# A change to a kernel

A Trainium2 kernel in raw Bass. Each change is traced through the code before it is run; then its result is given, and at the end why.

## The inputs

From the reference program:

~~~python
D_MODEL = 1024
BATCH = 1
SEQ = 1024
DEPTH = 1
DEC_BATCH = 8
DEC_SEQ = 8
PAST_LEN = 2048
PAGE_SIZE = 128
GLA_HEADS = 4
GLA_DK = 128
GLA_DV = 256
GLA_RANK = 16
GLA_TAU = 16.0
GLA_CHUNK = 64
SWA_HEADS = 16
SWA_KV_HEADS = 2
SWA_GROUP = SWA_HEADS // SWA_KV_HEADS
SWA_HEAD_DIM = 64
WINDOW = 128
SWA_BLOCK = WINDOW
PEER_HEADS = 8
PEER_NKEYS = 128
PEER_N_EXPERTS = PEER_NKEYS * PEER_NKEYS
PEER_QDIM = 256
PEER_HALF = PEER_QDIM // 2
PEER_TOPK = 16
PEER_BLOCK = 256
EPS = 1e-6
GLA_QK = GLA_HEADS * GLA_DK
GLA_V = GLA_HEADS * GLA_DV
SWA_Q = SWA_HEADS * SWA_HEAD_DIM
SWA_KV = SWA_KV_HEADS * SWA_HEAD_DIM
IN_SIZES = (GLA_QK, GLA_QK, GLA_V, GLA_V, GLA_RANK, SWA_Q, SWA_KV, SWA_KV, D_MODEL, D_MODEL)
IN_WIDTH = sum(IN_SIZES)
kernel_name = "gla_swa_sink_peer_hybrid_step"
_drawn_inputs = setup_inputs
def setup_inputs(seed: int = 0) -> dict:
    key = jax.random.key(seed)
    ks = jax.random.split(key, 24)
    f32 = jnp.float32
    nrm = lambda k, shp, s: jax.random.normal(k, shp, f32) * s
    win_buf = min(WINDOW, PAST_LEN)
    return {
        "x_prompt": nrm(ks[0], (BATCH, SEQ, D_MODEL), 1.0),
        "x_sample": nrm(ks[1], (DEC_BATCH, DEC_SEQ, D_MODEL), 1.0),
        "cache_win_k": nrm(ks[2], (DEPTH, DEC_BATCH, win_buf, SWA_KV_HEADS, SWA_HEAD_DIM), 1.0),
        "cache_win_v": nrm(ks[3], (DEPTH, DEC_BATCH, win_buf, SWA_KV_HEADS, SWA_HEAD_DIM), 1.0),
        "state_gla": nrm(ks[4], (DEPTH, DEC_BATCH, GLA_HEADS, GLA_DK, GLA_DV), 1.0),
        "norm_mix": 1.0 + nrm(ks[5], (DEPTH, D_MODEL), 0.02),
        "w_in": nrm(ks[6], (DEPTH, D_MODEL, IN_WIDTH), D_MODEL ** -0.5),
        "gla_w_decay": nrm(ks[7], (DEPTH, GLA_RANK, GLA_QK), GLA_RANK ** -0.5),
        "gla_b_decay": nrm(ks[8], (DEPTH, GLA_QK), 0.1),
        "gla_norm": 1.0 + nrm(ks[9], (DEPTH, GLA_DV), 0.02),
        "swa_sinks": nrm(ks[10], (DEPTH, SWA_HEADS), 0.5),
        "w_branch_a": nrm(ks[11], (DEPTH, GLA_V, D_MODEL), GLA_V ** -0.5),
        "w_branch_b": nrm(ks[12], (DEPTH, SWA_Q, D_MODEL), SWA_Q ** -0.5),
        "w_out": nrm(ks[13], (DEPTH, D_MODEL, D_MODEL), D_MODEL ** -0.5),
        "norm_ffn": 1.0 + nrm(ks[14], (DEPTH, D_MODEL), 0.02),
        "peer_w_q": nrm(ks[15], (DEPTH, D_MODEL, PEER_HEADS * PEER_QDIM), D_MODEL ** -0.5),
        "peer_keys1": nrm(ks[16], (DEPTH, PEER_HEADS, PEER_NKEYS, PEER_HALF), PEER_HALF ** -0.5),
        "peer_keys2": nrm(ks[17], (DEPTH, PEER_HEADS, PEER_NKEYS, PEER_HALF), PEER_HALF ** -0.5),
        "peer_u": nrm(ks[18], (DEPTH, PEER_N_EXPERTS, D_MODEL), D_MODEL ** -0.5),
        "peer_v": nrm(ks[19], (DEPTH, PEER_N_EXPERTS, D_MODEL), PEER_HEADS ** -0.5),
        "norm_final": 1.0 + nrm(ks[20], (D_MODEL,), 0.02),
    }
def setup_inputs(seed=0):
    import zlib
    import numpy as np
    out = dict(_drawn_inputs(seed))
    spreads = {}
    factors = {'gla_norm': 3.549, 'swa_sinks': 8.0, 'norm_final': 8.688, 'norm_ffn': 3.212}
    for name, (base, spread) in spreads.items():
        noise = np.random.default_rng([zlib.crc32(name.encode()), seed]).standard_normal(out[name].shape)
        drawn = base * np.exp(spread * noise) if base else spread * noise
        out[name] = __import__('jax').numpy.asarray(drawn.astype(out[name].dtype))
    for name, factor in factors.items():
        out[name] = (out[name] * factor).astype(out[name].dtype)
    return out
~~~

## The kernel

This version passes the check below. Parts that the changes do not touch are left out, as marked.

~~~python
import math
from contextlib import ExitStack
import concourse.bass as bass
from concourse import mybir
F32 = mybir.dt.float32
F32R = mybir.dt.float32r
U32 = mybir.dt.uint32
ALU = mybir.AluOpType
ACT = mybir.ActivationFunctionType
AX_X = mybir.AxisListType.X
P = 128
D = 1024
KT = D // P
SEQ = 1024
SEQS = 8
STEPS = 8
NSAMP = SEQS * STEPS
TOK = SEQ + NSAMP
TILES = SEQ // P
BANK = 512
GLA_HEADS, DK, DV, RANK = 4, 128, 256, 16
# ... lines 22 to 25 left out
SWA_HEADS, KV_HEADS, HD, WINDOW = 16, 2, 64, 128
GROUP = SWA_HEADS // KV_HEADS
MASKED = -1e30
HEADS, NKEYS, HALF, TOPK = 8, 128, 128, 16
# ... lines 30 to 32 left out
def wait(eng, sem, value):
    if not isinstance(value, int) or value > 0:
        eng.wait_ge(sem, value)
class Chain:
    def __init__(self, eng, sem):
        self.eng, self.sem, self.n = eng, sem, 0
# ... lines 39 to 53 left out
WIDTH = 2 * P
SMALL = RANK + 2 * KV_HEADS * HD
KV = KV_HEADS * HD
# ... lines 57 to 63 stand in the diff
BLOCK = 3 * P
class Span:
    def __init__(self, first, count, before, base, stretch):
        self.first, self.count = first, count
        self.n = count * P
        self.blocks = self.n // BLOCK
        self.index = before.index + 1 if before else 0
        self.item0 = before.item0 + before.items if before else 0
        self.tiles0 = before.tiles0 + before.count if before else 0
        self.blocks0 = before.blocks0 + before.blocks if before else 0
        self.base, self.stretch = base, stretch
        self.chunk_item, x = [0], 12.0
        self.item_x, self.item_us = [], []
# ... lines 77 to 83 left out
        self.decay_x = x + 2.0
        for kind in KINDS:
# ... lines 86 to 90 left out
        self.items = len(self.item_x)
        self.chunk_item.append(self.items)
        self.end_x = x
    def at(self, x):
        return self.base + self.stretch * x
    def end(self):
        return self.at(self.end_x + 4.0)
    def low_items(self):
        return range(self.count + self.blocks, self.count + 2 * self.blocks)
    def items_until(self, kind):
        return self.chunk_item[len(KINDS) - KINDS[::-1].index(kind) + 1]
    def last_item(self, c):
        return self.item0 + self.chunk_item[c + 1] - 1
def merged(*streams):
    waiting = []
    for n, stream in enumerate(streams):
        place = next(stream, None)
        if place is not None:
            waiting.append((place, n, stream))
    while waiting:
        first = min(waiting, key=lambda item: item[:2])
        waiting.remove(first)
        place = next(first[2], None)
        if place is not None:
            waiting.append((max(place, first[0]), first[1], first[2]))
GROUP_TILES = 3
FEED_TILES = ((0,), (1, 2), (3, 4, 5), (6, 7, 8))
# ... lines 118 to 121 left out
MIX_US = 80.0
SAMPLE_US = 150.0
# ... lines 124 to 132 stand in the diff
    U_RING, V_RING = 8, 8
    RING = 3
    BR_PIECES, WO_PIECES, WQ_PIECES = KT, D // WIDTH, HEADS
    PIECES = BR_PIECES + WO_PIECES + WQ_PIECES
    x_dram, u_dram, v_dram, y_dram = i_("x"), i_("u"), i_("v"), o_["y"]
    with ExitStack() as ctx:
        def sb(name, shape, dt=F32):
            return ctx.enter_context(nc.sbuf_tensor(name, shape, dt))
# ... lines 141 to 145 left out
        S = sb("S", [P, GLA_HEADS, DV])
        g_final = sb("e_g_final", [P, D])
        def shared(fill):
            room = Room()
# ... lines 150 to 166 stand in the diff
                r.w, r.wl = [], []
                for part in range(2):
                    with nc.sbuf_tensor(f"{tag}w{part}", [P, KT * SMALL], F32) as raw:
# ... lines 170 to 176 stand in the diff
        top_idx = sb("e_top_idx", [P, 2, TOPK], U32)
        top_idxf = sb("e_top_idxf", [P, 2, TOPK])
# ... lines 179 to 197 left out
        stat = sb("e_stat", [P, 8])
# ... lines 199 to 213 left out
        zw = sb("e_zw", [P, 2, QUAD, 32 * LANE + 31])
        hy = sb("e_hy", [P, D])
        yo = sb("e_yo", [P, D])
        v_ring = sb("e_v_rows", [P, V_RING, D])
        with nc.sbuf_tensor("m_low", [P, HOLD_AT], F32):
# ... lines 219 to 230 stand in the diff
            r.kk = sb("kk", [P, KV_HEADS, 2, P])
            r.vv = sb("vv", [P, 2, KV])
            r.mask = sb("mask", [P, 2, 2 * P])
            r.causal = sb("causal", [P, P])
            r.sinks = sb("sinks", [P, SWA_HEADS])
            r.rel = sb("rel", [P, 2, SUBS, P])
            r.squares = sb("squares", [P, D], mybir.dt.bfloat16)
            r.oa = sb("oa", [P, D])
            r.qt = sb("qt", [P, 2, P])
            r.qb = sb("qb", [P, 2, P])
            r.eb = sb("eb", [P, 2, P])
            r.kp = sb("kp", [P, 2, P])
            r.kpT = sb("kpT", [P, 2, P])
            r.scm = sb("scm", [P, 2, P])
            r.s = sb("s", [P, SWA_HEADS, 2 * P])
            r.m = sb("m", [P, 4, SWA_HEADS])
            r.e_sum = sb("e_sum", [P, SWA_HEADS])
            r.pT = sb("pT", [P, 2, 4, P])
        def sample_fill(r, sb):
            N = NSAMP
            r.q = sb("n_q", [P, GLA_HEADS, N])
            r.k = sb("n_k", [P, GLA_HEADS, N])
            r.b = sb("n_b", [P, GLA_HEADS, N])
            r.v = sb("n_v", [P, D])
            r.gate = sb("n_gate", [P, D])
            r.oa = sb("n_oa", [P, D])
            r.obT = sb("n_obT", [P, KT, N])
            r.stat = sb("n_stat", [P, 4, GLA_HEADS])
# ... lines 259 to 281 left out
            r.pT_new = sb("n_pT_new", [STEPS, SEQS, P])
# ... lines 283 to 288 stand in the diff
            r.gates = sb("f_gates", [P, 2, 2, BLOCK])
            r.xn = sb("f_xn", [P, 2, D])
# ... lines 291 to 297 stand in the diff
        A.oaT, A.obT = M.oaT, M.obT
# ... lines 299 to 327 left out
        m_done = sem("j_m_done")
        staged = sem("j_staged")
        stored = [sem(f"j_stored{s}") for s in range(3)]
        z_done = sem("j_z_done")
# ... lines 332 to 342 stand in the diff
        gate_ready = sem("m_gate_ready")
# ... lines 344 to 351 left out
        rel_ready = sem("m_rel_ready")
        ex_done = sem("m_ex_done")
        kq_ready = sem("m_kq_ready")
        sc_done = sem("m_sc_done")
        kpT_ready = sem("m_kpT_ready")
        scm_ready = sem("m_scm_ready")
        su_done = sem("m_su_done")
# ... lines 359 to 462 left out
        def feed_of(t):
# ... lines 464 to 470 stand in the diff
            if t == 0:
                feed_at[0] = (max(place, early.end()) + 2.0, 0.95)
        feed_at[1] = (max(place, feed_at[0][0] + feed_us(0) * feed_at[0][1]) + 4.0, 1.05)
        place = feed_at[1][0] + (feed_us(1) + 6.0) * feed_at[1][1]
        for g in range(2, FEEDS):
            stretch = (1.05, 1.25)[g - 2]
            spans.append(Span(GROUP_TILES * (g - 1), GROUP_TILES, spans[-1], place, stretch))
            place = spans[-1].end() + 8.0
            for t in MIX_PHASES[g - 1]:
                mix_at[t] = (place, stretch)
                place += MIX_US * stretch
            if g == FEEDS - 1:
                sample_at = (place + 16.0, stretch)
# ... lines 484 to 490 stand in the diff
        def mix(t, x):
            base, stretch = mix_at[t]
            return base + stretch * x
        def sample(x):
            base, stretch = sample_at
            return base + stretch * x
# ... lines 497 to 503 left out
        for g in range(1, FEEDS):
            first = (FEED_TILES[g][0] * HEADS - 2) * TOPK
# ... lines 506 to 508 left out
        def at(t, h=0, k=0.0):
            if t < LAST:
                return at_slot((t * HEADS + h) * TOPK + k)
            if t == LAST:
                return at_slot(LAST * P + (h * (TOPK // 2) + k) * 1.5)
            return at_slot(LAST * P + P * 0.75 + (h * TOPK + k) * 0.5)
# ... lines 515 to 529 left out
        def held(g, kind, i):
            return kind in TOKEN_KINDS and g.first + i < LAST
        def held_by(t, kind):
            span = spans[t // GROUP_TILES]
            return span.item0 + span.items_until(kind)
# ... lines 535 to 540 stand in the diff
            return early_ps if g.index == 0 else late_ps
        def chunk_view(buffer, c):
            width = SMALL if c == 0 else WIDTH
# ... lines 544 to 548 left out
        def project_rows(sp, g, r):
            yield g.at(0.0)
            if g.index:
                after_feed(sp, g.index)
            sp.dma_start(r.g_mix[:, :], i_("g_mix").to_broadcast([P, D])).then_inc(j_consts, 16)
            sp.dma_start(r.w_decay[:, :], i_("w_decay")).then_inc(j_consts, 16)
            sp.dma_start(r.b_decay[:, :], i_("b_decay")).then_inc(j_consts, 16)
            for i in range(g.count):
                yield x_at(g, i - 2) + 4.5
                n = g.tiles0 + i
                wait(sp, j_turned, 2 * (n - 1))
                row = (g.first + i) * P
                sp.dma_start(r.x[:, i % 2, :], x_dram[row:row + P, :]).then_inc(x_in[i % 2], 16)
        def project_weights(sp, g, r):
            for c in range(CHUNKS):
                yield g.at(0.5) if c < 2 else g.at(g.item_x[g.chunk_item[c - 1] - 1] + 4.5)
                q = CHUNKS * g.index + c
                if c < 2 and g.index:
                    after_feed(sp, g.index)
                if c >= 2:
                    sp.wait_ge(m_done, g.last_item(c - 2) + 1)
                if c == 0:
                    sp.dma_start(r.w[q % 2][:, :], i_("w_small").rearrange("p k n -> p (k n)")).then_inc(w_in[q % 2], 16)
                else:
                    sp.dma_start(r.w[q % 2][:, 0:KT * WIDTH], i_("w_big")[c - 1]).then_inc(w_in[q % 2], 16)
        def project_out(sp, g, r):
            def put(n, dst, src):
                item = g.item0 + n
                sp.wait_ge(staged, item + 1)
                sp.dma_start(dst, src).then_inc(stored[item % 3], 16)
            def out_at(n):
                return g.at(g.item_x[n] + g.item_us[n] + 2.0)
            def stage(n, width):
                return r.stage[:, (g.item0 + n) % 3, 0:width]
            n = 0
            for i in range(g.count):
                yield out_at(n)
                row = (g.first + i) * P
                put(n, z_kv[row:row + P, :], stage(n, 2 * KV))
                n += 1
            for b in range(g.blocks):
                yield out_at(n)
                col = g.first * P + b * BLOCK
                put(n, z_kT[:, col:col + BLOCK], stage(n, BLOCK))
                n += 1
            n += g.blocks
            for c, kind in enumerate(KINDS):
                nth = c - KINDS.index(kind)
                if kind in TOKEN_KINDS:
                    col = TOKEN_KINDS[kind] + nth * WIDTH
                    for i in range(g.count):
                        yield out_at(n)
                        row = (g.first + i) * P
                        if not held(g, kind, i):
                            put(n, z_tok[row:row + P, col:col + WIDTH], stage(n, WIDTH))
                        n += 1
                else:
# ... lines 606 to 627 stand in the diff
                yield x_at(g, i) + 0.5
                act.wait_ge(x_in[i % 2], 16 * (x_loads(g, i) + 1))
                act.activation(r.junk[:, :], r.x[:, i % 2, :], ACT.Square, accum_out=r.stat[:, i, 0:1]).then_inc(j_sq, 1)
                yield x_at(g, i) + 1.5
                act.wait_ge(j_rt_in, n + 1)
                act.activation(r.stat[:, i, 2:3], r.stat[:, i, 1:2], ACT.Sqrt).then_inc(j_rt, 1)
# ... lines 634 to 661 left out
        def project_take(act, g, r):
            def take_at(n):
                return g.at(g.item_x[n] + g.item_us[n] + 0.5)
            def take(n, width, func, scale=1.0):
                item = g.item0 + n
                act.wait_ge(m_done, item + 1)
                wait(act, stored[item % 3], 16 * stores_before(item))
                act.activation(r.stage[:, item % 3, 0:width], ps_of(g)[item % 3][:, 0:width], func, scale=scale).then_inc(staged, 1)
# ... lines 670 to 678 left out
            for b in range(g.blocks):
                yield take_at(n)
                item = g.item0 + n
                act.wait_ge(m_done, item + 1)
                act.activation(r.low[:, b * BLOCK:(b + 1) * BLOCK], ps_of(g)[item % 3][0:RANK, 0:BLOCK], ACT.Copy).then_inc(staged, 1)
                n += 1
            for c, kind in enumerate(KINDS):
                func = {"gg": ACT.Silu, "ga": ACT.Sigmoid, "gb": ACT.Sigmoid}.get(kind, ACT.Copy)
                nth = c - KINDS.index(kind)
                for i in range(g.count if kind in TOKEN_KINDS else 2 * g.blocks):
                    yield take_at(n)
                    if held(g, kind, i):
                        item = g.item0 + n
# ... lines 692 to 706 stand in the diff
                act.wait_ge(abs_done, 3 * head + 2)
                act.activation(r.la, r.la, ACT.Ln, bias=1.0).then_inc(abs_done, 1)
        def project_norm_dve(dve, chain, g, r):
            for i in range(g.count):
# ... lines 711 to 713 left out
                dve.tensor_scalar(r.stat[:, i, 1:2], r.stat[:, i, 0:1], 1.0 / D, EPS, ALU.mult, ALU.add).then_inc(j_rt_in, 1)
# ... lines 715 to 717 left out
                if i == 0:
                    dve.wait_ge(j_consts, 48 * (g.index + 1))
                dve.scalar_tensor_tensor(out=r.x[:, i % 2, :], in0=r.x[:, i % 2, :], scalar=r.stat[:, i, 3:4],
                                         in1=r.g_mix[:, :], op0=ALU.mult, op1=ALU.mult).then_inc(j_xn, 1)
        def project_low_rows(dve, g, r):
            for i in range(g.count):
                n = g.tiles0 + i
                for c in range(2):
                    yield turn_at(g, i) + 1.5 + 0.8 * c
                    dve.wait_ge(xh_ready, 2 * n + c + 1)
                    cols = slice(i * P, (i + 1) * P)
# ... lines 729 to 738 left out
        def project_decay_dve(dve, chain, g, r):
            for j in range(GLA_HEADS):
                head = GLA_HEADS * g.index + j
                yield decay_at(g, j) + 1.5
                dve.wait_ge(j_consts, 48 * (g.index + 1))
                wait(dve, b_ready, head)
                for b in range(g.blocks):
                    dve.wait_ge(z_done, GLA_HEADS * g.blocks0 + g.blocks * j + b + 1)
                    dve.tensor_scalar(r.z[:, b * BLOCK:(b + 1) * BLOCK], z_ps[b][:, 0:BLOCK], r.b_decay[:, j:j + 1], None,
                                      ALU.add).then_inc(z_taken, 1)
                yield decay_at(g, j) + 6.0 * g.blocks * g.stretch
                dve.wait_ge(abs_done, 3 * (head + 1))
                chain.link(dve.scalar_tensor_tensor(out=r.z, in0=r.z, scalar=0.0, in1=r.la, op0=ALU.min, op1=ALU.subtract))
                yield decay_at(g, j) + 7.0 * g.blocks * g.stretch
                for i in range(g.count):
                    cols = slice(i * P, (i + 1) * P)
# ... lines 755 to 761 stand in the diff
                yield turn_at(g, i)
                pe.wait_ge(j_xn, n + 1)
# ... lines 764 to 769 left out
        def project_products(pe, g, r):
            def product(n, c, width, lhs, rhs, first, last_of_chunk):
                item, q = g.item0 + n, CHUNKS * g.index + c
                wait(pe, staged, item - 2)
                out = ps_of(g)[item % 3][:, 0:width]
                for k in range(KT):
# ... lines 776 to 780 left out
                    if k == KT - 1:
                        last.then_inc(m_done, 1)
# ... lines 783 to 816 left out
        def project_decay(pe, g, r):
            for j in range(GLA_HEADS):
                yield decay_at(g, j)
                pe.wait_ge(staged, g.item0 + g.count + 2 * g.blocks)
                pe.wait_ge(j_consts, 48 * (g.index + 1))
                pe.wait_ge(xl_ready, 2 * (g.tiles0 + g.count))
                for b in range(g.blocks):
                    done = GLA_HEADS * g.blocks0 + g.blocks * j + b
                    if j:
# ... lines 826 to 837 stand in the diff
            sp.dma_start(M.sq[:, :, :], z_feat[8:16, :, t * P:(t + 1) * P].rearrange("h p n -> p h n")).then_inc(swa_in, 16)
# ... lines 839 to 846 left out
        def mix_phase(t):
            return [n for n, tiles in enumerate(MIX_PHASES) if t in tiles][0]
        def mix_first(t):
            return t == MIX_PHASES[mix_phase(t)][0]
        def mix_last(t):
            return t == MIX_PHASES[mix_phase(t)][-1]
        def mix_loads(sp, t):
            if mix_first(t):
# ... lines 855 to 864 stand in the diff
                sp.dma_start(M.sinks[:, :], i_("sinks").to_broadcast([P, SWA_HEADS])).then_inc(m_consts, 16)
# ... lines 866 to 873 stand in the diff
                load_values(sp, t + 1)
        def group_place(t):
            g = feed_of(t)
            i = t - FEED_TILES[g][0]
            return g, i, slice(i * P, (i + 1) * P)
        def mix_out(sp, t):
            yield mix(t, 71.0)
            sp.wait_ge(oa_ready, t + 1)
            sp.dma_start(oa_rows[t], M.oa[:, :]).then_inc(oa_stored, 16)
            yield mix(t, 81.5)
            sp.wait_ge(obT_ready, 2 * (t + 1))
            sp.dma_start(ob_cols[t].rearrange("p (k n) -> p k n", k=KT), M.obT[:, t % GROUP_TILES, :, :]).then_inc(ob_stored, 16)
        def mix_copies(sp):
            yield mix(MIX_PHASES[-1][0], 30.0)
            for dst, src in ((o_["pk"], z_kv[SEQ - WINDOW:SEQ, 0:KV]), (o_["pv"], z_kv[SEQ - WINDOW:SEQ, KV:2 * KV])):
                sp.dma_start(dst, src).then_inc(out_copied, 16)
            for dst, src, new in ((o_["sk"], i_("cache_k_rows"), 0), (o_["sv"], i_("cache_v_rows"), KV)):
                sp.dma_start(dst[:, 0:WINDOW - STEPS, :], src[:, STEPS:WINDOW, :]).then_inc(out_copied, 16)
                sp.dma_start(dst[:, WINDOW - STEPS:WINDOW, :],
                             z_kv[SEQ:TOK, new:new + KV].rearrange("(b s) c -> b s c", s=STEPS)).then_inc(out_copied, 16)
            yield mix(TILES - 1, 68.0)
            sp.wait_ge(S_ready, GLA_HEADS * TILES)
            sp.dma_start(o_["ps"].rearrange("h d e -> d h e"), S[:, :, :]).then_inc(out_copied, 16)
# ... lines 897 to 908 left out
            return (ps_a, ps_c)[i % 2]
# ... lines 910 to 916 stand in the diff
            for j in range(SUBS):
                ref = M.b[:, s, h, j * SUB + SUB // 2:j * SUB + SUB // 2 + 1]
                act.activation(M.rel[:, h % 2, j, :], M.b[:, s, h, :], ACT.Exp, bias=ref, scale=-1.0)
            act.activation(M.qt[:, h % 2, :], M.qt[:, h % 2, :], ACT.Exp)
            act.activation(M.eb[:, h % 2, :], M.b[:, s, h, :], ACT.Exp)
            act.activation(M.kp[:, h % 2, :], M.b[:, s, h, :], ACT.Exp, bias=M.b[:, s, h, P - 1:P], scale=-1.0).then_inc(ex_done, 1)
        def norm_squares(act, r, t, n):
            for h in range(GLA_HEADS):
                if h == 0:
                    act.wait_ge(o_done, GLA_HEADS * (t + 1))
                act.activation(r.oa[0:n, h * DV:(h + 1) * DV], O[0:n, h * DV:(h + 1) * DV], ACT.Square,
                               accum_out=r.stat[0:n, 0, h:h + 1]).then_inc(m_sq, 1)
        def out_take(act, t, h):
            act.wait_ge(o_done, GLA_HEADS * t + h + 1)
            cols = slice(h * DV, (h + 1) * DV)
# ... lines 932 to 934 left out
            act.activation(M.squares[:, cols], out_of(h), ACT.Square, accum_out=M.stat[:, 0, h:h + 1]).then_inc(o_taken, 1)
        def norm_root(act, r, t, n):
            act.wait_ge(m_rt_in, t + 1)
            act.activation(r.stat[0:n, 2, :], r.stat[0:n, 1, :], ACT.Sqrt).then_inc(m_rt, 1)
# ... lines 939 to 978 left out
        def mix_turn_act(act, t):
            g, i, cols = group_place(t)
# ... lines 981 to 985 left out
        def mix_turn(pe, t):
            g, i, cols = group_place(t)
            for c in range(2):
# ... lines 989 to 991 left out
                for j in range(4):
                    k = 4 * c + j
                    last = pe.transpose(turn_ps(c)[:, j * P:(j + 1) * P], M.oa[:, k * P:(k + 1) * P], ident[:, :])
                last.then_inc(oa_turned, 1)
        def oa_left(eng, t):
            g, i, cols = group_place(t - 1)
            if kept(g):
                eng.wait_ge(oa_turned, 2 * t)
# ... lines 1000 to 1016 stand in the diff
            wait(dve, o_done, i - 1)
            chain.step(dve.scalar_tensor_tensor(out=M.qt[:, h % 2, :], in0=M.qt[:, h % 2, :], scalar=EXP_CLAMP,
                                                in1=M.q[:, s, h, :], op0=ALU.min, op1=ALU.mult))
            chain.step(dve.tensor_tensor(M.qb[:, h % 2, :], M.q[:, s, h, :], M.eb[:, h % 2, :], ALU.mult))
            dve.tensor_tensor(M.kp[:, h % 2, :], M.k[:, s, h, :], M.kp[:, h % 2, :], ALU.mult).then_inc(kq_ready, 1)
        def masked(dve, t, h):
            i = GLA_HEADS * t + h
            dve.wait_ge(sc_done, i + 1)
            dve.tensor_tensor(M.scm[:, h % 2, :], score_of(h), M.causal[:, :], ALU.mult).then_inc(scm_ready, 1)
        def advance(dve, t, h):
            i = GLA_HEADS * t + h
            dve.wait_ge(su_done, i + 1)
            dve.scalar_tensor_tensor(out=S[:, h, :], in0=S[:, h, :], scalar=M.eb[:, h % 2, P - 1:P],
                                     in1=update(h), op0=ALU.mult, op1=ALU.add).then_inc(S_ready, 1)
        def gate_of(r, t):
            return r.gate if t == TILES else hold[:, 1, t % GROUP_TILES, :]
        def gate_norm(dve, r, t, n):
            gate = gate_of(r, t)
            if t < TILES:
                dve.wait_ge(staged, held_by(t, "gg"))
# ... lines 1037 to 1047 left out
        def norm_out(dve, chain, r, t, n):
# ... lines 1049 to 1051 left out
            for h in range(GLA_HEADS):
                cols = slice(h * DV, (h + 1) * DV)
# ... lines 1054 to 1139 left out
        def gla_update(pe, t, h):
# ... lines 1141 to 1144 left out
            pe.matmul(update(h), M.kpT[:, h % 2, :], hold[:, 0, t % GROUP_TILES, h * DV:(h + 1) * DV], start=True, stop=True).then_inc(su_done, 1)
        def mix_pe(pe, t):
            for i in range(SWA_HEADS // 2):
# ... lines 1148 to 1156 left out
                for j in range(2):
# ... lines 1158 to 1160 left out
                    pe.matmul(score_pair(i, j), M.sq[half:half + HD, i, :],
                                     M.kk[half:half + HD, 2 * i // GROUP, :, :].rearrange("d a n -> d (a n)"),
                                     start=True, stop=True).then_inc(s_done, 1)
# ... lines 1164 to 1170 stand in the diff
                yield mix(t, (32.0, 41.0, 53.4, 59.6)[h])
                gla_out(pe, t, h)
# ... lines 1173 to 1208 left out
        def sample_loads(sp):
            r, cols = N_, slice(SEQ, TOK)
            yield sample(-4.0)
# ... lines 1212 to 1217 stand in the diff
            sp.dma_start(r.causal[:, :], i_("samp_causal")).then_inc(n_gla_ins, 16)
            sp.dma_start(r.seg_rows[:, :], i_("seg_rows")).then_inc(n_gla_ins, 16)
            sp.dma_start(r.v[0:NSAMP, :], z_tok[cols, 0:D]).then_inc(n_gla_ins, 16)
            for h in range(2):
                sp.dma_start(r.st[:, h, :, :], i_("state")[:, h, :, :].rearrange("b d e -> d b e")).then_inc(n_st_in, 16)
                sp.wait_ge(n_st_in, 16 * (h + 1))
            yield sample(6.0)
            for half in range(2):
                sp.dma_start(r.sq[:, half:SWA_HEADS:2, :],
                             z_feat[8:16, half * HD:(half + 1) * HD, cols].rearrange("c d n -> d c n")).then_inc(n_ins, 16)
            for g in range(KV_HEADS):
                sp.dma_start(r.kk[:, :, g, 0:WINDOW], i_("cache_kT")[:, :, g, :]).then_inc(n_ins, 16)
                sp.dma_start(r.kk[:, :, g, WINDOW:KEYS],
                             z_kT[g * HD:(g + 1) * HD, cols].rearrange("d (b s) -> d b s", s=STEPS)).then_inc(n_ins, 16)
            sp.dma_start(r.vv[:, :, :], i_("cache_v")).then_inc(n_ins, 16)
            sp.dma_start(r.v_new[:, :, :], z_kv[cols, KV:2 * KV].rearrange("(b s) c -> s b c", s=STEPS)).then_inc(n_ins, 16)
            sp.dma_start(r.mask[:, :], i_("samp_mask")).then_inc(n_ins, 16)
            sp.dma_start(r.sink[:, :], i_("sink_rows")).then_inc(n_ins, 16)
            sp.dma_start(r.gn[:, :], i_("gla_norm").to_broadcast([P, DV])).then_inc(n_ins, 16)
            sp.dma_start(r.gate[0:NSAMP, :], z_tok[cols, D:2 * D]).then_inc(vgate_in, 16)
        def sample_states(sp):
            r = N_
            for h in range(GLA_HEADS):
                yield sample(22.0 * h + 21.5)
                sp.wait_ge(S_ready, HEADS0 + SEQS * (h + 1))
                sp.dma_start(o_["ss"][:, h, :, :].rearrange("b d e -> d b e"), r.st[:, h % 2, :, :]).then_inc(n_st_out, 16)
                if h + 2 < GLA_HEADS:
                    yield sample(22.0 * h + 26.0)
                    sp.wait_ge(n_st_out, 16 * (h + 1))
                    sp.dma_start(r.st[:, h % 2, :, :], i_("state")[:, h + 2, :, :].rearrange("b d e -> d b e")).then_inc(n_st_in, 16)
            yield sample(98.0)
            sp.wait_ge(oa_ready, TILES + 1)
            for half in range(2):
                sp.dma_start(oa_rows[LAST, half * NSAMP:(half + 1) * NSAMP, :], r.oa[0:NSAMP, :]).then_inc(oa_stored, 16)
            yield sample(142.0)
            sp.wait_ge(obT_ready, 2 * TILES + 1)
            for half in range(2):
                sp.dma_start(ob_cols[LAST].rearrange("p (k n) -> p k n", k=KT)[:, :, half * NSAMP:(half + 1) * NSAMP],
                             r.obT[:, :, :]).then_inc(ob_stored, 16)
# ... lines 1257 to 1288 left out
        def sample_dve(dve, chain):
            r, N = N_, NSAMP
            def exponents(h):
                s = h % 2
                blocks = r.b[:, h, :].rearrange("p (s i) -> p s i", s=SEQS)
# ... lines 1294 to 1466 left out
        def first_keys(sp):
            yield keys_at(0)
            sp.dma_start(A.keys[:, :, :], i_("keys")).then_inc(f_consts, 16)
        def feed_gates(sp, g):
            for j in range(KT):
# ... lines 1472 to 1478 left out
                cols = slice(first_tile(g) * P, tiles_by(g) * P)
# ... lines 1480 to 1559 left out
        def feed_residual(dve, g):
            for c in range(WO_PIECES):
                for i in range(size(g)):
                    yield feed(g, wo_at(g, c, i) + 4.0)
                    item = WO_PIECES * first_tile(g) + size(g) * c + i
# ... lines 1565 to 1567 left out
                    cols = slice(c * WIDTH, (c + 1) * WIDTH)
# ... lines 1569 to 1582 left out
        def feed_turn(pe, g):
            for what in range(1 if kept(g) else 0, 2):
                for i in range(size(g)):
                    n, row = turns_before(g) + own_turns(g) * what + i, first_tile(g) + i
                    yield feed(g, norm_at(g, i) + 7.0 if what else oa_at(g, i))
                    if what:
                        pe.wait_ge(f_xn_ready, row + 1)
                        src = room(g).xn[:, row % 2, :]
                    else:
                        pe.wait_ge(oa_in[i % 2], 16 * (i // 2 + 1))
                        src = room(g).xn[:, i % 2, :]
# ... lines 1594 to 1603 left out
        def feed_branches(pe, g):
            slot = first_tile(g) % GROUP_TILES
            for j in range(KT):
                q, n = PIECES * g + j, KT * g + j
                for b in range(2):
# ... lines 1609 to 1623 left out
                    src = room(g).obT if b else room(g).oaT
# ... lines 1625 to 1629 left out
        def feed_out(pe, g):
            for c in range(WO_PIECES):
                for i in range(size(g)):
                    yield feed(g, wo_at(g, c, i))
                    item, q = WO_PIECES * first_tile(g) + size(g) * c + i, PIECES * g + BR_PIECES + c
# ... lines 1635 to 1686 left out
        for t in range(LAST + 1):
            for n in range(HEADS * slots(t)):
                place, count = at(t, n // slots(t), n % slots(t)), P * t + n
# ... lines 1690 to 1706 left out
        def score_loads(sp):
            for q in range(1, HEADS * (LAST + 1) // 2):
# ... lines 1709 to 1714 left out
                sp.dma_start(sc[:, q % 2, :, :].rearrange("p h n -> p (h n)"),
                             scores[t, :, h * 2 * NKEYS:(h + 2) * 2 * NKEYS]).then_inc(sc_in[q % 2], 16)
# ... lines 1717 to 1735 left out
                sp.dma_start(y_dram[t * P:t * P + n, :], yo[0:n, :]).then_inc(y_stored, 16)
        @block.sync
# ... lines 1738 to 1746 stand in the diff
            merged(*streams, score_loads(sp), expert_rows(sp), expert_out(sp))
            sp.wait_ge(out_copied, 16 * 7)
# ... lines 1749 to 1751 left out
        def _(pool):
# ... lines 1753 to 1763 left out
            def u_gather(t, h, k):
                count = P * t + h * slots(t) + k
                wait(pool, u_used, count - U_RING + 1)
                index = expert_pair[:, h, k:k + 1] if t == LAST else expert[:, t % 2, h, k:k + 1]
# ... lines 1768 to 1836 left out
        def _(act):
            act.wait_ge(made, 5)
            streams = []
# ... lines 1840 to 1996 left out
        def finish_dve(dve, chain):
            for t in range(LAST + 1):
# ... lines 1999 to 2002 left out
                for c in range(2):
                    cols = slice(c * BANK, (c + 1) * BANK)
# ... lines 2005 to 2019 left out
        def _(dve):
            chain, side = Chain(dve, vstep), Chain(dve, sstep)
            dve.wait_ge(made, 5)
            streams = []
# ... lines 2024 to 2046 left out
        def expert_sums(pe):
            for t in range(LAST + 1):
                lanes = tokens(t) // 32
                for c in range(32):
# ... lines 2051 to 2056 left out
                    first, hot_col = P * t + lanes * c, 32 * at_c + 31 - c
                    for half in range(2):
                        cols = slice(half * BANK, (half + 1) * BANK)
# ... lines 2060 to 2067 left out
        def _(pe):
            pe.wait_ge(made, 5)
            streams = []
# ... lines 2071 to 2080 left out
        def sem(name):
            if name not in named:
                named[name] = ctx.enter_context(nc.semaphore(name))
            return named[name]
        stages(nc, sem, i, o)
def stages(nc, sem, i, o):
    scratch = lambda name, shape: nc.dram_tensor(name, shape, F32, kind="Internal").ap()
    z_tok = scratch("z_tok", (ROWS, 2 * D))
    z_feat = scratch("z_feat", (32, P, ROWS))
    z_kv = scratch("z_kv", (ROWS, 2 * KV))
    z_kT = scratch("z_kT", (KV, ROWS))
    z_b = scratch("z_b", (GLA_HEADS, P, ROWS))
# ... lines 2093 to 2100 left out
def kernel(**inputs):
# ... lines 2102 to 2108 left out
    gq, gk, gv, gg, glr, sq, sk, ga, gb = 0, 512, 1024, 2048, 3072, 3088, 4112, 4368, 5392
# ... lines 2110 to 2117 left out
    first = np.concatenate([np.full((P, P), MASKED), window[:, P:]], 1)
    step = np.arange(P)[:, None] % STEPS
    late = np.arange(WINDOW + STEPS)[None, :]
# ... lines 2121 to 2159 left out
~~~

## The check

Each version is built for the chip and then run in the instruction-level simulator with its race detector on. The run must end, and the outputs must be finite and agree with the reference within bounds. A version can fail by a data race, a semaphore race, a deadlock, NaN or inf, wrong values, a read of memory that it has not written, or a refusal by the build. The simulator fills memory that was never written with NaN and refuses most reads of bytes that still belong to an earlier tile.

## Change 1, to the kernel above

~~~diff
--- before.py
+++ after.py
@@ -57,7 +57,7 @@
 LAST = TILES
 ROWS = (TILES + 1) * P
 SPLITS = 4
-KINDS = (["gq"] * 2 + ["gk"] * 2 + ["v"] * 4 + ["sq"] * 4 + ["gg"] * 4 + ["ga"] * 4 + ["gb"] * 4)
+KINDS = (["v"] * 4 + ["sq"] * 4 + ["gq"] * 2 + ["gk"] * 2 + ["gg"] * 4 + ["ga"] * 4 + ["gb"] * 4)
 TOKEN_KINDS = {"v": 0, "gg": D}
 FEATURE_KINDS = {"gq": 0, "gk": 4, "sq": 8, "ga": 16, "gb": 24}
 CHUNKS = 1 + len(KINDS)
@@ -124,9 +124,9 @@
 KEYS = WINDOW + STEPS
 PER_BANK = BANK // KEYS
 QUAD = P // 32
-LANE = 8
-PAD = 64
-HOLD_AT = 18200
+LANE = 4
+FRONT = 1168
+HOLD_AT = 19224
 FIRST_ROWS = (HEADS - 2) * TOPK
 def layer_stage(nc, sem, i_, o_, z_tok, z_feat, z_kv, z_kT, z_b, oa_rows, ob_cols, h_rows, xn_rows, scores):
     QSCALE = DK ** -0.5
@@ -150,17 +150,19 @@
             with ExitStack() as held:
                 fill(room, lambda name, shape, dt=F32: held.enter_context(nc.sbuf_tensor(name, shape, dt)))
             return room
-        def project_room(tag, n):
+        def project_room(tag, n, under_keys):
             def fill(r, sb):
+                r.stage = sb(tag + "stage", [P, 3, BLOCK])
+                r.b_decay = sb(tag + "b_decay", [P, GLA_HEADS])
+                r.stat = sb(tag + "stat", [P, n // P, 4])
+                r.g_mix = sb(tag + "g_mix", [P, D])
+                r.junk = sb(tag + "junk", [P, D], mybir.dt.bfloat16)
+                late = sb(tag + "late", [P, max(3 * n, 2 * D)])
+                r.w_decay = sb(tag + "w_decay", [RANK, GLA_HEADS * DK])
+                if under_keys:
+                    sb(tag + "spare", [P, DK * GLA_HEADS])
                 r.xh = sb(tag + "xh", [P, KT, n], F32R)
                 r.xl = sb(tag + "xl", [P, KT, n], F32R)
-                r.stage = sb(tag + "stage", [P, 3, BLOCK])
-                r.g_mix = sb(tag + "g_mix", [P, D])
-                r.junk = sb(tag + "junk", [P, D], mybir.dt.bfloat16)
-                r.w_decay = sb(tag + "w_decay", [RANK, GLA_HEADS * DK])
-                r.b_decay = sb(tag + "b_decay", [P, GLA_HEADS])
-                r.stat = sb(tag + "stat", [P, n // P, 4])
-                late = sb(tag + "late", [P, max(3 * n, 2 * D)])
                 r.x = late[:, 0:2 * D].rearrange("p (s n) -> p s n", s=2)
                 r.z, r.la, r.low = late[:, 0:n], late[:, n:2 * n], late[0:RANK, 2 * n:3 * n]
                 r.wh = sb(tag + "wh", [P, KT * SMALL], F32R)
@@ -170,7 +172,7 @@
                         r.w.append(raw)
                     r.wl.append(sb(f"{tag}wl{part}", [P, KT * SMALL], F32R))
             return shared(fill)
-        rooms = [project_room("ja_", BLOCK)]
+        rooms = [project_room("ja_", BLOCK, False)]
         u_ring = sb("e_u_rows", [P, U_RING, D])
         sc = sb("e_sc", [P, 2, 2, 2 * NKEYS])
         top_val = sb("e_top_val", [P, 2, TOPK])
@@ -219,12 +221,12 @@
             with nc.sbuf_tensor("m_hold", [P, 2, GROUP_TILES, D], F32) as raw:
                 hold = raw
         def mix_fill(r, sb):
-            sb("m_pad", [P, PAD])
+            sb("m_front", [P, FRONT])
             r.oaT = hold[:, 0, :, :].rearrange("p i (k n) -> p i k n", k=KT)
             r.obT = hold[:, 1, :, :].rearrange("p i (k n) -> p i k n", k=KT)
-            r.q = sb("q", [P, 2, GLA_HEADS, P])
-            r.k = sb("k", [P, 2, GLA_HEADS, P])
-            r.b = sb("b", [P, 2, GLA_HEADS, P])
+            r.b = sb("b", [P, GROUP_TILES, GLA_HEADS, P])
+            r.q = sb("q", [P, GROUP_TILES, GLA_HEADS, P])
+            r.k = sb("k", [P, GROUP_TILES, GLA_HEADS, P])
             r.stat = sb("p_stat", [P, 4, GLA_HEADS])
             r.gn = sb("gn", [P, DV])
             r.sq = sb("sq", [P, KT, P])
@@ -283,6 +285,7 @@
         def feed_fill(r, sb):
             r.oaT = r.xnT = M.oaT
             r.obT = M.obT
+            r.s_sb = sb("f_s_sb", [P, 2, GROUP_TILES, 2 * NKEYS])
             r.ring = sb("f_ring", [P, RING, KT * WIDTH])
             r.mT = sb("f_mT", [P, KT, BLOCK])
             r.hs = hold[:, 1, :, :]
@@ -291,7 +294,6 @@
             r.g_ffn = sb("f_g_ffn", [P, D])
             r.keys = sb("f_keys", [P, 2 * HEADS, NKEYS])
             r.q_sb = sb("f_q_sb", [P, 2, BLOCK])
-            r.s_sb = sb("f_s_sb", [P, 2, GROUP_TILES, 2 * NKEYS])
             r.stat = sb("f_stat", [P, GROUP_TILES, 4])
         M, N_ = shared(mix_fill), shared(sample_fill)
         F = shared(feed_fill)
@@ -332,11 +334,10 @@
         z_taken = sem("j_z_taken")
         abs_done = sem("j_abs")
         b_ready = sem("j_b")
-        b_stored = sem("j_b_stored")
+        qkb_stored = sem("j_qkb_stored")
         m_consts = sem("m_consts")
         o_taken = sem("m_o_taken")
         zeroed = sem("m_zeroed")
-        gla_in = [sem(f"m_gla_in{s}") for s in range(2)]
         swa_in = sem("m_swa_in")
         vv_in = sem("m_vv_in")
         vgate_in = sem("m_vgate_in")
@@ -464,7 +465,7 @@
             return [g for g in range(FEEDS) if t in FEED_TILES[g]][0]
         mix_at, feed_at, spans = {}, {}, [Span(0, GROUP_TILES, None, 0.0, 1.0)]
         early = spans[0]
-        place = max(early.decay_x + 52.0, early.item_x[early.items_until("sq") - 1] + 14.0)
+        place = max(early.decay_x + 52.0, early.item_x[early.items_until("gk") - 1] + 14.0)
         for t, stretch in zip(MIX_PHASES[0], (1.3, 1.2, 1.05)):
             mix_at[t] = (place, stretch)
             place += MIX_US * stretch
@@ -484,7 +485,7 @@
                 place += 16.0 + SAMPLE_US * stretch
             feed_at[g] = (place + (4.0 if kept(g) else 10.0), stretch)
             place = feed_at[g][0] + (feed_us(g) + 6.0) * stretch
-        rooms += 2 * [project_room("jb_", BLOCK)]
+        rooms += 2 * [project_room("jb_", BLOCK, True)]
         def feed(g, x):
             base, stretch = feed_at[g]
             return base + stretch * x
@@ -535,6 +536,8 @@
         low_items = [span.item0 + n for span in spans for n in span.low_items()]
         low_items += [span.item0 + span.chunk_item[c] + i for span in spans for c, kind in enumerate(KINDS, 1)
                       for i in range(span.count) if held(span, kind, i)]
+        low_items += [span.item0 + span.chunk_item[c] + i for span in spans for c, kind in enumerate(KINDS, 1)
+                      for i in range(2 * span.blocks) if kind in ("gq", "gk")]
         def stores_before(item):
             return sum(1 for n in range(item % 3, item, 3) if n not in low_items)
         def ps_of(g):
@@ -606,22 +609,27 @@
                     for half in range(2):
                         for b in range(g.blocks):
                             yield out_at(n)
+                            if kind in ("gq", "gk"):
+                                n += 1
+                                continue
                             col = g.first * P + b * BLOCK
                             put(n, z_feat[FEATURE_KINDS[kind] + 2 * nth + half, :, col:col + BLOCK], stage(n, BLOCK))
                             n += 1
         def decay_at(g, j):
             return g.at(g.decay_x + 10.0 * g.blocks * j)
-        def project_decay_out(sp, g, r):
-            for j in range(GLA_HEADS):
-                yield decay_at(g, j) + 9.0 * g.blocks * g.stretch
-                sp.wait_ge(b_ready, GLA_HEADS * g.index + j + 1)
-                sp.dma_start(z_b[j, :, g.first * P:g.first * P + g.n], r.la).then_inc(b_stored, 16)
+        def sample_keys_out(sp):
+            g = spans[-1]
+            last = g.items_until("gk") - 1
+            yield g.at(g.item_x[last] + g.item_us[last] + 2.0)
+            sp.wait_ge(staged, g.item0 + last + 1)
+            sp.wait_ge(b_ready, GLA_HEADS * len(spans))
+            for dst, src in ((z_b[:, :, SEQ:TOK], M.b), (z_feat[4:8, :, SEQ:TOK], M.k), (z_feat[0:4, :, SEQ:TOK], M.q)):
+                sp.dma_start(dst.rearrange("h p n -> p h n"), src[:, LAST % GROUP_TILES, :, 0:NSAMP]).then_inc(qkb_stored, 16)
         def after_items(sp, g, n):
             for s in range(3):
                 sp.wait_ge(stored[s], 16 * stores_before(g.item0 + n + (s - g.item0 - n) % 3))
         def after_project(sp, g):
             after_items(sp, g, g.items)
-            sp.wait_ge(b_stored, 16 * GLA_HEADS * (g.index + 1))
         def project_norm_act(act, g, r):
             for i in range(g.count):
                 n = g.tiles0 + i
@@ -692,15 +700,23 @@
                         act.wait_ge(m_done, item + 1)
                         act.activation(hold[:, TOKEN_KINDS[kind] // D, i, nth * WIDTH:(nth + 1) * WIDTH],
                                        ps_of(g)[item % 3][:, 0:WIDTH], func).then_inc(staged, 1)
+                    elif kind in ("gq", "gk"):
+                        item, head = g.item0 + n, 2 * nth + i
+                        act.wait_ge(m_done, item + 1)
+                        if g.index:
+                            act.wait_ge(b_ready, GLA_HEADS * (g.index + 1))
+                        act.activation((M.q if kind == "gq" else M.k)[:, :, head, :],
+                                       ps_of(g)[item % 3][:, 0:BLOCK].rearrange("p (i n) -> p i n", i=GROUP_TILES), func,
+                                       scale=QSCALE if kind == "gq" else 1.0).then_inc(staged, 1)
                     else:
-                        take(n, WIDTH if kind in TOKEN_KINDS else BLOCK, func, QSCALE if kind == "gq" else 1.0)
+                        take(n, WIDTH if kind in TOKEN_KINDS else BLOCK, func)
                     n += 1
         def project_decay_act(act, g, r):
             for j in range(GLA_HEADS):
                 head = GLA_HEADS * g.index + j
                 yield decay_at(g, j) + 3.0 * g.blocks * g.stretch
                 act.wait_ge(z_taken, g.blocks * (j + 1) + GLA_HEADS * g.blocks0)
-                wait(act, b_stored, 16 * head)
+                wait(act, b_ready, head)
                 act.activation(r.la, r.z, ACT.Abs).then_inc(abs_done, 1)
                 act.wait_ge(abs_done, 3 * head + 1)
                 act.activation(r.la, r.la, ACT.Exp, scale=-1.0).then_inc(abs_done, 1)
@@ -755,7 +771,8 @@
                     kept = keep[:, 1 if g.first + i == LAST else 0, :]
                     chain.step(dve.tensor_tensor_scan(r.la[:, cols], kept, r.z[:, cols], 0.0, ALU.mult, ALU.add))
                 chain.settle()
-                dve.tensor_scalar(r.la, r.la, 1.0 / 16.0, None, ALU.mult).then_inc(b_ready, 1)
+                dve.tensor_scalar(M.b[:, :, j, :], r.la.rearrange("p (i n) -> p i n", i=GROUP_TILES), 1.0 / 16.0, None,
+                                  ALU.mult).then_inc(b_ready, 1)
         def project_turn(pe, g, r):
             for i in range(g.count):
                 n = g.tiles0 + i
@@ -826,12 +843,6 @@
                         pe.wait_ge(z_taken, done - g.blocks + 1)
                     pe.matmul(z_ps[b][:, 0:BLOCK], r.w_decay[:, j * DK:(j + 1) * DK], r.low[:, b * BLOCK:(b + 1) * BLOCK],
                               start=True, stop=True).then_inc(z_done, 1)
-        def load_gla(sp, t):
-            s = t % 2
-            wait(sp, su_done, GLA_HEADS * (t - 1))
-            cols = slice(t * P, (t + 1) * P)
-            for dst, src in ((M.b, z_b[:, :, cols]), (M.k, z_feat[4:8, :, cols]), (M.q, z_feat[0:4, :, cols])):
-                sp.dma_start(dst[:, s, :, :], src.rearrange("h p n -> p h n")).then_inc(gla_in[s], 16)
         def load_swa(sp, t):
             old, start_col, width = (1, 0, P) if t == 0 else (0, t * P - P, 2 * P)
             wait(sp, s_done, SWA_HEADS * t)
@@ -855,10 +866,8 @@
                 yield mix(t, -4.0)
                 if t == 0:
                     after_items(sp, early, early.items_until("sq"))
-                    sp.wait_ge(b_stored, 16 * GLA_HEADS)
                 else:
                     after_project(sp, spans[mix_phase(t)])
-                load_gla(sp, t)
                 load_swa(sp, t)
                 sp.dma_start(M.mask[:, :, :], i_("mask")).then_inc(m_consts, 16)
                 sp.dma_start(M.causal[:, :], i_("causal")).then_inc(m_consts, 16)
@@ -866,8 +875,6 @@
                 sp.dma_start(M.gn[:, :], i_("gla_norm").to_broadcast([P, DV])).then_inc(m_consts, 16)
                 load_values(sp, t)
             if not mix_last(t):
-                yield mix(t, 10.0)
-                load_gla(sp, t + 1)
                 yield mix(t, 24.0)
                 load_swa(sp, t + 1)
                 yield mix(t, 82.0)
@@ -910,7 +917,7 @@
         def exp_at(h):
             return (4.0, 7.0, 39.5, 47.8)[h]
         def gla_exp(act, t, h):
-            i, s = GLA_HEADS * t + h, t % 2
+            i, s = GLA_HEADS * t + h, t % GROUP_TILES
             act.wait_ge(rel_ready, i + 1)
             wait(act, o_done, i - 1)
             wait(act, sc_done, i - 1)
@@ -1000,17 +1007,19 @@
             else:
                 eng.wait_ge(oa_stored, 16 * (i + 1))
         def exponents(dve, chain, t, h):
-            i, s = GLA_HEADS * t + h, t % 2
+            i, s = GLA_HEADS * t + h, t % GROUP_TILES
             if h == 0:
-                dve.wait_ge(gla_in[s], 48 * (t // 2 + 1))
+                dve.wait_ge(b_ready, GLA_HEADS * (t // GROUP_TILES + 1))
             wait(dve, sc_done, i - 1)
             blocks = M.b[:, s, h, :].rearrange("p (j i) -> p j i", j=SUBS)
             view = M.qt[:, h % 2, :].rearrange("p (j i) -> p j i", j=SUBS)
             dve.tensor_tensor(view, blocks, blocks[:, :, SUB // 2:SUB // 2 + 1].to_broadcast([P, SUBS, SUB]),
                               ALU.subtract).then_inc(rel_ready, 1)
         def rescale(dve, chain, t, h):
-            i, s = GLA_HEADS * t + h, t % 2
+            i, s = GLA_HEADS * t + h, t % GROUP_TILES
             dve.wait_ge(ex_done, i + 1)
+            if h == 0:
+                dve.wait_ge(staged, held_by(t, "gk"))
             chain.step(dve.scalar_tensor_tensor(out=M.rel[:, h % 2, :, :], in0=M.rel[:, h % 2, :, :], scalar=EXP_CLAMP,
                                                 in1=M.k[:, s, h, :].unsqueeze(1).to_broadcast([P, SUBS, P]),
                                                 op0=ALU.min, op1=ALU.mult))
@@ -1164,7 +1173,6 @@
             for h in range(GLA_HEADS):
                 yield mix(t, (28.0, 36.8, 45.0, 56.6)[h])
                 if h == 0:
-                    pe.wait_ge(gla_in[t % 2], 48 * (t // 2 + 1))
                     pe.wait_ge(staged, held_by(t, "v"))
                     pe.wait_ge(s_taken, SWA_HEADS * (t + 1))
                 gla_scores(pe, t, h)
@@ -1212,6 +1220,7 @@
             sp.wait_ge(oa_stored, 16 * (TILES - FEED_TILES[KEPT][0]))
             sp.wait_ge(ob_stored, 16 * (TILES - FEED_TILES[KEPT][0]))
             sp.wait_ge(S_ready, HEADS0)
+            sp.wait_ge(qkb_stored, 48)
             for dst, src in ((r.b, z_b[:, :, cols]), (r.k, z_feat[4:8, :, cols]), (r.q, z_feat[0:4, :, cols])):
                 sp.dma_start(dst[:, :, :], src.rearrange("h p n -> p h n")).then_inc(n_gla_ins, 16)
             sp.dma_start(r.seg_cols[:, :, :], i_("seg_cols")).then_inc(n_gla_ins, 16)
@@ -1738,9 +1747,9 @@
         def _(sp):
             streams = []
             for g, r in zip(spans, rooms):
-                streams += [project_rows(sp, g, r), project_weights(sp, g, r), project_out(sp, g, r), project_decay_out(sp, g, r)]
+                streams += [project_rows(sp, g, r), project_weights(sp, g, r), project_out(sp, g, r)]
             streams += [mix_loads(sp, t) for t in range(TILES)] + [mix_out(sp, t) for t in range(TILES) if not kept(feed_of(t))]
-            streams += [mix_copies(sp), first_keys(sp), sample_loads(sp), sample_states(sp)]
+            streams += [sample_keys_out(sp), mix_copies(sp), first_keys(sp), sample_loads(sp), sample_states(sp)]
             for g in range(FEEDS):
                 streams += [feed_loads(sp, g), feed_gates(sp, g), feed_rows(sp, g), feed_pieces(sp, g),
                             feed_rows_out(sp, g), feed_scores_out(sp, g)]
~~~

### Trace

1. Inventory, in diff order.
 - `KINDS`: `v` and `sq` now precede `gq` and `gk`.
 - `LANE` 8→4, `PAD` becomes `FRONT = 1168`, `HOLD_AT` 18200→19224.
 - `project_room`: small buffers first, plus a `spare` for the `jb_` room.
 - `M.b/q/k`: 2 slots become `GROUP_TILES` = 3, in order b, q, k. `f_s_sb` moves to the front.
 - Semaphores: `b_stored` and `gla_in` go, `qkb_stored` comes.
 - First mix place now follows `gk`. `low_items` gains the gq and gk items.
 - `project_out` skips those items. `sample_keys_out` replaces `project_decay_out`, and `after_project` loses a wait.
 - ACT writes q and k from PSUM into `M`; DVE writes b into `M.b`.
 - `load_gla` goes. `exponents`, `rescale` and `gla_exp` index `t % 3`. One PE wait goes. `sample_loads` waits for `qkb_stored` 48.

2. Space, in fp32 words per partition. `zw` was 2·4·287 = 2296 and is 2·4·159 = 1272, a saving of 1024; `HOLD_AT` grows by 1024. The two cancel exactly. The jb room: 1152+4+12 = 1168, g_mix 1024, junk 512, late 2048, w_decay 512, spare 512, so xh starts at about 5776. xh and xl add 6144, wh 2176, and each part 2176, because `wl` is allocated after its `raw` closes: about 18448, below 19224. The feed buffers printed sum to 18188. M grows by 1104+1536 = 2640; its printed buffers without `rel` sum to 16768, and `rel` is 256·SUBS. SUBS is in unseen lines; 8 would give 18816.

3. What lies under M in the jb room? M.b at 1168..2704 covers g_mix and junk. M.q at 2704..4240 covers about late[0:1536]. M.k at 4240..5776 covers late's tail, w_decay and spare. Stage ends at 1152, below FRONT, and xh starts about where k ends. If small tensors were padded, only the old `stat` could slide under M.b, and it is dead by the decay; xh would move away from k.

4. Does writing M.b at j=0 hit a live g_mix or junk? The z matmul waits `xl_ready, 2 * (g.tiles0 + g.count)`, which follows every turned tile and so every `j_xn`. The Square that fills junk precedes `j_rt_in` and `j_xn`. Both are finished.

5. Does writing M.q destroy z, la or low? The ACT branch has `if g.index: act.wait_ge(b_ready, GLA_HEADS * (g.index + 1))`. For span 1 that is 8, the end of head 3, whose last act is to read la. PE has by then read low and w_decay for all four heads. Span 0 uses the ja room, which is allocated elsewhere, so it needs no such wait.

6. Could that wait deadlock ACT, which must itself run `project_decay_act`? ACT's decay for j=3 sits at `decay_x + 30` plus 3 stretched units. gq now follows 12 v items and 8 sq items, each with KT = 8 steps of several matmuls 256 or 384 wide. The exact item times are left out. The reorder puts roughly twenty items before the first gq take, against some 37 units of decay, so the decay instructions should be queued first. PE reaches its third gq product only with staged from earlier items, again behind the decay. No cycle shows in the printed lines.

7. la reuse: ACT now does `wait(act, b_ready, head)` before Abs writes la. For head 5 it needs 5, meaning head 4's read of la is complete. The removed DMA was the only other reader. `project_decay_dve` retains its own `b_ready` wait for z.

8. Shapes: `M.b[:, :, j, :]` is [P,3,128], and la's 384 split as (3,128) matches. In `M.q[:, :, head, :]`, head = 2·nth+i with nth 0,1 and i 0,1 gives heads 0..3. ACT reads PSUM fp32 and writes SBUF, which is legal; DVE reads and writes SBUF.

9. Readers. `exponents` waits `b_ready` at 4·(t//3+1): t=0 needs 4, t=4 needs 8, t=7 needs 12. ACT's reads of M.b follow through `rel_ready`. `rescale` waits `held_by(t, "gk")`; gq is staged before gk on the same in-order engine. DVE waiting on its own increment is safe if the decay is earlier in its order: the first mix is at least 52 after `decay_x`, later ones come after the span's end. The PE wait removed covered loads whose data reach PE through `rel`, `qt`, `qb` and `kp`; the `gla_scores` body is unseen, but `kq_ready` is the semaphore made for this.

10. Can span 1 overwrite M while tiles 0..2 still read it? SP issues span 1's rows and weights behind `after_feed(sp, g.index)`. Its items need `m_done`, which needs those weights. Feed 1 consumes tiles 1 and 2, whose outputs follow all q, k and b reads. The body of `after_feed` is unseen, but the old layout already required it: old s_sb at about 16640 lay under w1 (about 15760..17936), loaded behind that same call. This also covers s_sb's new place under stage and g_mix.

11. Store accounting: gq and gk join `low_items`, and `project_out` advances n with `continue`, so `stores_before` agrees with the number of `put` calls. PSUM reuse still goes by `staged`, incremented once per item. For t=0, `after_items(... items_until("sq"))` covers kv, kT and sq stores, all that `load_swa` needs.

12. Sample: `sample_keys_out` waits gk staged and `b_ready` 12, then sends slot 8 % 3 = 2, columns 0:64, in three DMAs. `sample_loads` needs 48, the full total of the three, before it reads the scratch or overwrites M's bytes. The destination rows and columns match the later reads.

13. `LANE` 4: the window at 32·at_c+31−c, 32 wide, holds column 32·at_c+31 and excludes 32·at_c+63; its maximum end fits 32·4+31. The ring's waits are in unseen lines.

14. Forecast: no certain fault is found. The riskiest access is ACT's write of M.q over live z, la and low, closed by the `b_ready` wait. Remaining doubt lies in the unseen `LANE` waits, SUBS and the static ACT order. A pass is expected.

Verdict before the run: it passes the check (chance of passing: 75 in 100).

### Result

The version failed with a data race.

~~~text
RaceCondition: Single-core race (core 0)
WRITE(qt) without proper synchronization with prior op READ(jb_wh) which is PE instruction #4167, but this WRITE is only synchronized with PE instructions through #4162.
Prior Instruction I-25745 :  PE Matmult out=[dt.float32@X_set:[[2560, 128], [1, 384]]] in=[dt.float32r@jb_xl_set+384:[[3072, 128], [1, 384]], dt.float32r@jb_wh_set+256:[[2176, 128], [1, 128]]] start_tensor_calc=False stop_tensor_calc=False tile_size=(128, 128) tile_position=(0, 0) 
Current Instruction I-15203 : DVE TensorTensor wait:S[m_sc_done]>=11 out=[dt.float32@qt_set:[[256, 128], [1, 128]]] in=[dt.float32@b_set:[[1536, 128], [1, 128]], dt.float32@b_set+8:[[1536, 128], [16, 8], [0, 16]]] op=AluOpType.subtract  update:S[m_rel_ready]++1
~~~

## Trying a fix

The write is DVE's subtract into `M.qt`; `m_sc_done` >= 11 makes i = 12, so t = 3, h = 0. The unordered read is a PE product on `jb_wh`, seen only through #4162, not #4167. `FRONT` and the buffers printed before `qt`, with SUBS = 8, put `qt` at 12080..12336, inside `jb_wh` at about 11920..14096. The first `exponents` formerly waited for `gla_in`, whose loads SP issued after `after_project`. Replacing it by `b_ready` >= 8 proves only the decay finished, while span 1's later products remain. A repair can make DVE wait for every item of the span at the first tile of phases 1 and 2. `staged` counts each item after its `m_done`; `rel_ready` carries the order to ACT's scratch writes. Phase 0 uses the ja room and overlaps its span deliberately.

~~~diff
--- before.py
+++ after.py
@@ -1011,4 +1011,7 @@
             if h == 0:
                 dve.wait_ge(b_ready, GLA_HEADS * (t // GROUP_TILES + 1))
+                if t and mix_first(t):
+                    span = spans[mix_phase(t)]
+                    dve.wait_ge(staged, span.item0 + span.items)
             wait(dve, sc_done, i - 1)
             blocks = M.b[:, s, h, :].rearrange("p (j i) -> p j i", j=SUBS)
~~~

At t = 3 and t = 6, DVE now follows the span's last `staged`, hence its last PE product, before writing `qt`. Later tiles and `gla_exp` inherit that order. Both mixes are placed after `end()`, and the removed load chain already imposed this dependence, so deadlock is unlikely. No space or store count changes. The remaining risk is another dependence formerly carried by `b_stored` or `gla_in`, or the `LANE` change, which this early stop may have hidden. Chance of passing: 80 in 100.

The patched version passed the check.

The run confirms that the wait closes the race and that nothing hidden behind it fails; the patched version was not run on a chip. It cures the fault. `staged` also waits for ACT's last take, slightly more than PE's reads need. "Phase 0 uses the ja room" is false: span 0's projection does, by `rooms = [project_room("ja_", BLOCK, False)]`; tiles 0 to 2 are mixed in M.

## Why change 1 failed

The deciding rule comes from the message and the Trainium skill's architecture overview: engines run independently, and unsynchronised access to the same memory is a real hazard. Before the change, `after_project`, then `load_gla`, then `dve.wait_ge(gla_in[s], ...)` carried the end of span 1 to DVE; removing the load removed that order. A chip could overwrite weights in use; how often it would do so was not measured.

The trace in hindsight. Step 9 went wrong. Its "later ones come after the span's end" is true of DVE's own order, which is all it was used for, but the step sought no order against PE: `place = spans[-1].end() + 8.0` only positions instructions within each engine's stream. It makes DVE wait for nothing on PE.

The step checked that the data `exponents` reads were ready. It did not check that the bytes of its output `M.qt` were free. Steps 3 to 5 mapped only b, q and k over the jb room, and step 10 asked only whether span 1 overwrites M, never the reverse.

The sums were at hand: step 2 gave the start of `xh` and the sizes up to `wh`, and tried the 8 SUBS that place `qt`.

Step 9 accounted for the removed PE wait by its data alone. DVE's removed `gla_in` wait also carried `after_project`; the patched version puts that order back with `staged`. Step 14 therefore named the wrong riskiest access.

To carry over. When a load or a wait is removed, list what its semaphore also ordered, and check every first write into overlaid memory against the previous owner's last reads and writes. A scheduled position in one engine's stream orders nothing on another engine.
